# A change to a kernel

A Trainium2 kernel in Tile. Each change is traced through the code before it is run; then its result is given, and at the end why.

## The inputs

From the reference program:

~~~python
D_MODEL = 2048
BATCH = 1
SEQ = 256
DEPTH = 1
MIX_WIDTH = D_MODEL
DIFF_WIDTH = MIX_WIDTH // 2
MLA_WIDTH = MIX_WIDTH - DIFF_WIDTH
DIFF_HEAD_DIM = 64
DIFF_V_DIM = 2 * DIFF_HEAD_DIM
DIFF_HEADS = DIFF_WIDTH // DIFF_V_DIM
DIFF_ROT_DIM = DIFF_HEAD_DIM // 4
ROPE_THETA = 500000.0
LAMBDA_INIT_STD = 0.1
MLA_V_DIM = 128
MLA_HEADS = MLA_WIDTH // MLA_V_DIM
MLA_NOPE_DIM = 128
MLA_ROPE_DIM = 64
MLA_ROPE_THETA = 10000.0
Q_LORA_RANK = D_MODEL // 4
KV_LORA_RANK = D_MODEL // 8
D_FF = 4 * D_MODEL
Q_BLOCK = 128
NORM_EPS = 1e-6
N_MOD = 6
DIFF_Q_COLS = DIFF_HEADS * 2 * DIFF_HEAD_DIM
DIFF_K_COLS = DIFF_HEADS * 2 * DIFF_HEAD_DIM
DIFF_V_COLS = DIFF_HEADS * DIFF_V_DIM
IN_COLS = DIFF_Q_COLS + DIFF_K_COLS + DIFF_V_COLS + Q_LORA_RANK + KV_LORA_RANK + MLA_ROPE_DIM
HEAD_DIM = 64
A_Q_HEADS = 12
A_KV_HEADS = 4
A_GROUP = A_Q_HEADS // A_KV_HEADS
WINDOW = 128
BLOCK = 128
B_HEADS = 12
C_HEADS = 4
C_HEAD_DIM = 128
MEM_TOKENS = 256
N_BRANCHES = 3
EPS = 1e-6
def setup_inputs(seed=0):
    out = dict(first_inputs(seed))
    for name, value in second_inputs(seed + 1).items():
        if name != "x":
            out[name + "_2"] = value
    return out
def setup_inputs(seed=0):
    import zlib
    import numpy as np
    out = dict(_drawn_inputs(seed))
    spreads = {}
    factors = {'g_norm_mix': 8.0,
     'lambda_q1': 46.634,
     'lambda_k1': 64.0,
     'lambda_q2': 8.0,
     'lambda_k2': 8.0,
     'g_diff_sub': 7.286,
     'g_q_a': 8.0,
     'g_kv_a': 8.0,
     'g_norm_ffn': 3.498,
     'g_final': 2.795,
     'norm_gain_2': 7.348,
     'mem_norm_gain_2': 8.0,
     'q_gain_a_2': 8.0,
     'k_gain_a_2': 8.0,
     'sinks_a_2': 64.0,
     'q_gain_b_2': 8.0,
     'k_gain_b_2': 8.0,
     'q_gain_c_2': 8.0,
     'k_gain_c_2': 8.0}
    for name, (base, spread) in spreads.items():
        noise = np.random.default_rng([zlib.crc32(name.encode()), seed]).standard_normal(out[name].shape)
        drawn = base * np.exp(spread * noise) if base else spread * noise
        out[name] = __import__('jax').numpy.asarray(drawn.astype(out[name].dtype))
    for name, factor in factors.items():
        out[name] = (out[name] * factor).astype(out[name].dtype)
    return out
~~~

## The kernel

This version passes the check below. Parts that the changes do not touch are left out, as marked.

~~~python
import math
from contextlib import ExitStack
import numpy as np
import concourse.bass as bass
import concourse.tile as tile
from concourse import mybir
from concourse._compat import with_exitstack
F32 = mybir.dt.float32
F32R = mybir.dt.float32r
I32 = mybir.dt.int32
AF = mybir.ActivationFunctionType
ALU = mybir.AluOpType
AX = mybir.AxisListType
P = 128
T = 256
D = 2048
KT = D // P
EPS = 1e-6
BIG = 1e30
LAMBDA_INIT = 0.8 - 0.6 * float(np.exp(-0.3 * 0))
MLA_H, DIFF_H = 8, 8
A_ORDER = [0, 3, 1, 4, 2, 5, 6, 9, 7, 10, 8, 11]
NG = 4
GK = KT // NG
W_IN_STRIPS = [(512, 2), (320, 2)] + [(512, 2)] * 6
W2_STRIPS = [(512, 2), (512, 2), (268, 2), (512, 2), (512, 2), (512, 2), (384, 2), (384, 2), (512, 2)]
SMALL = {}
_off = 0
for _n, _w in [
    ("c", 16), ("g_mix", 16), ("g_ffn", 16), ("g_final", 16), ("g_norm2", 16), ("g_mem", 16),
    ("b_ada", 96), ("g_q_a", 4), ("g_kv_a", 2), ("g_diff", 1), ("qga", 1), ("kga", 1), ("qgb", 1),
    ("kgb", 1), ("qgc", 1), ("kgc", 1), ("sinks", 12), ("b_forget", 12), ("lam", 256),
]:
    SMALL[_n] = (_off, _w)
    _off += _w
NSMALL = _off
CONST = {}
# ... lines 38 to 41 left out
NCONST = _off
def slopes():
    return [float(np.float32(2.0) ** np.float32(-8.0 * h / 12.0)) for h in range(1, 13)]
@with_exitstack
def block_kernel(ctx: ExitStack, tc: tile.TileContext, I: dict, out: bass.AP):
    nc = tc.nc
    PSUM = bass.MemoryType.PSUM
    cp = ctx.enter_context(tc.tile_pool(name="cp", bufs=1))
    ring = ctx.enter_context(tc.tile_pool(name="ring", bufs=1))
    up = ctx.enter_context(tc.tile_pool(name="up", bufs=1))
    tp = ctx.enter_context(tc.tile_pool(name="tp", bufs=1))
    pp = ctx.enter_context(tc.tile_pool(name="pp", bufs=1, space=PSUM))
    uid = [0]
    def nm(s):
        uid[0] += 1
        return f"{s}_{uid[0]}"
    def raw_t():
        return ring.tile([P, 1024], F32, tag="raw", bufs=6, name=nm("raw"))
    def U(shape=(P, 512), dt=F32, s="u"):
        return up.tile(list(shape), dt, tag="u", bufs=47, name=nm(s))
    def small(w, s="s"):
        return tp.tile([P, w], F32, tag="small", bufs=16, name=nm(s), padded_shape=[P, 64])
    def tmp(shape=(P, 256), s="t", bufs=5):
        return tp.tile(list(shape), F32, tag="tmp", bufs=bufs, name=nm(s))
    def att(shape=(P, 512), s="a"):
        return U(shape, F32, s)
    def ps_mm():
        return pp.tile([P, 512], F32, tag="mm", bufs=4, name=nm("mm"))
    def ps_sc():
        return pp.tile([P, 512], F32, tag="sc", bufs=2, name=nm("sc"))
    def ps_tp():
        return pp.tile([P, 512], F32, tag="tp", bufs=2, name=nm("tp"))
    consts = cp.tile([P, NCONST], F32, name="consts")
    smalls = cp.tile([P, NSMALL], F32, name="smalls")
    nc.sync.dma_start(smalls, I["smalls"])
    nc.sync.dma_start(consts, I["consts"])
    def C(n):
        o, w = CONST[n]
        return consts[:, o:o + w]
    def S(n, i=None):
        o, w = SMALL[n]
        return smalls[:, o:o + w] if i is None else smalls[:, o + i:o + i + 1]
    ident = C("ident")
    ones = cp.tile([P, P], F32, name="ones")
    nc.gpsimd.memset(ones, 1.0)
    neghalf = cp.tile([P, 32], F32, name="neghalf")
    nc.gpsimd.memset(neghalf, -0.5)
    def act(out_, in_, func=AF.Copy, **kw):
        return nc.scalar.activation(out_, in_, func, **kw)
    def ts(out_, in_, s1, op0, s2=None, op1=None, eng=None, **kw):
        eng = eng or nc.vector
        if op1 is None:
            return eng.tensor_scalar(out_, in_, s1, None, op0, **kw)
        return eng.tensor_scalar(out_, in_, s1, s2, op0, op1, **kw)
    def tt(out_, a, b, op, eng=None):
        return (eng or nc.vector).tensor_tensor(out_, a, b, op)
    def stt(out_, a, s, b, op0, op1, eng=None):
        return (eng or nc.vector).scalar_tensor_tensor(out_, a, s, b, op0, op1)
    def f(ap):
        return ap.bitcast(F32)
    def split(act_t, v):
        act(act_t[:, 0:T], v)
        tt(act_t[:, T:2 * T], v, f(act_t[:, 0:T]), ALU.subtract)
    def load_w(src, w):
        raw = raw_t()
        nc.sync.dma_start(raw[:, :w], src)
        hi = ring.tile([P, 1024], F32R, tag="hi", bufs=4, name=nm("hi"))
        act(hi[:, :w], raw[:, :w])
        lo = ring.tile([P, 1024], F32R, tag="lo", bufs=4, name=nm("lo"))
        tt(lo[:, :w], raw[:, :w], f(hi[:, :w]), ALU.subtract)
        return hi, lo
    def mm(o, a, b, start, stop, **kw):
        return nc.tensor.matmul(o, a, b, start=start, stop=stop, **kw)
    def tr(o, i):
        return nc.tensor.transpose(o, i, ident)
    def ws_mm(ps, wh, wl, a, start, stop):
        mm(ps[:, 0:512], wh, a, start, stop)
        mm(ps[:, 0:T], wl, a[:, 0:T], False, stop, skip_group_check=True)
    RATE_MEM, RATE_IN, RATE_IN3, RATE_ATT, RATE_OUT, RATE_FF = 1.0, 1.0, 0.7, 2.0, 0.9, 0.8
    ACC_POOL = True
    def ws_job(chunks, acts):
        ps = ps_mm()
        n = len(acts)
        k = 0
        for src in chunks:
            kc = min(8, n - k)
            hi, lo = load_w(src, kc * P)
            for j in range(kc):
                ws_mm(ps, hi[:, j * P:(j + 1) * P], lo[:, j * P:(j + 1) * P], acts[k], k == 0, k == n - 1)
                k += 1
        return ps
    def halves(ps, out_):
        t = tmp(s="hv")
        act(t, ps[:, T:2 * T])
        tt(out_, ps[:, 0:T], t, ALU.add)
    def xs_strip(srcs, kpc, n, acts, rate=0.0):
        ps = [ps_mm(), ps_mm()]
        last = len(acts) - 1
        k = 0
        for src in srcs:
            hi, lo = load_w(src, kpc * n)
            pump(rate)
            for j in range(kpc):
                wh, wl = hi[:, j * n:(j + 1) * n], lo[:, j * n:(j + 1) * n]
                a = acts[k]
                for t in range(2):
                    ah, al = a[:, t * P:(t + 1) * P], a[:, T + t * P:T + (t + 1) * P]
                    mm(ps[t][:, :n], ah, wh, k == 0, False)
                    mm(ps[t][:, :n], ah, wl, False, False)
                    mm(ps[t][:, :n], al, wh, False, k == last)
                k += 1
        return ps
    def rsqrt(out_, ssq, n, w):
        ts(out_, ssq, 1.0 / n, ALU.mult, EPS, ALU.add, eng=nc.gpsimd)
        tt(out_, out_, neghalf[:, :w], ALU.pow, eng=nc.gpsimd)
    def rstd_b(acc, n=D):
        return bcast(rstd_cols(acc, n))
    def sums(acc):
        ps = ps_tp()
        for t in range(2):
            mm(ps[:, t:t + 1], acc[:, t * P:(t + 1) * P], ones[:, 0:1], True, True)
        o = cp.tile([P, 2], F32, name=nm("cols"))
        nc.vector.tensor_copy(o, ps[:, 0:2])
        return o
    def rstd_cols(acc, n=D):
        o = sums(acc)
        rsqrt(o, o, n, 2)
        return o
    def bcast(cols):
        ps = ps_tp()
        for t in range(2):
            mm(ps[:, t * P:(t + 1) * P], cols[:, t:t + 1].to_broadcast([P, P]), ident, True, True)
        o = tp.tile([P, T], F32, tag="rstdb", bufs=2, name=nm("rstdb"))
        act(o, ps[:, :T])
        return o
    silu = cp.tile([P, 16], F32, name="silu")
    act(silu, S("c"), AF.Exp, scale=-1.0)
    ts(silu, silu, 1.0, ALU.add)
    nc.vector.reciprocal(silu, silu)
    tt(silu, silu, S("c"), ALU.mult)
    B0 = SMALL["b_ada"][0]
    def gemv(srcs, w):
        acc = None
        for k in range(KT):
            raw = ring.tile([P, 1024], F32, tag="mraw", bufs=4, name=nm("mraw"))
            nc.sync.dma_start(raw[:, :w], srcs[k])
            if k == 0:
                acc = raw
                ts(acc[:, :w], raw[:, :w], silu[:, 0:1], ALU.mult)
            else:
                stt(acc[:, :w], raw[:, :w], silu[:, k:k + 1], acc[:, :w], ALU.mult, ALU.add)
            if k < KT - 1:
                yield
        ps = ps_tp()
        for i in range(w // P):
            mm(ps[:, i:i + 1], acc[:, i * P:(i + 1) * P], ones[:, 0:1], True, True)
        return ps
    def mod_pair(which, g, gain):
        ps = yield from gemv([I["wada_p"][which, g, k] for k in range(KT)], 2 * GK * P)
        o = cp.tile([P, 2 * GK], F32, name=nm("modc"))
        b = B0 + 48 * which + g * GK
        tt(o[:, :GK], ps[:, :GK], smalls[:, b:b + GK], ALU.add)
        tt(o[:, GK:], ps[:, GK:2 * GK], smalls[:, b + 16:b + 16 + GK], ALU.add)
        o1 = SMALL[gain][0] + g * GK
        stt(o[:, GK:], o[:, GK:], 1.0, smalls[:, o1:o1 + GK], ALU.add, ALU.mult)
        mods[which, g] = o
        yield
    def mod_gate(which):
        o = cp.tile([P, 16], F32, name=nm("gate"))
        b = B0 + 48 * which + 32
        for h in range(2):
            ps = yield from gemv([I["wada_g"][which, h, k] for k in range(KT)], 1024)
            tt(o[:, 8 * h:8 * h + 8], ps[:, :8], smalls[:, b + 8 * h:b + 8 * h + 8], ALU.add)
            if h == 0:
                yield
        gates[which] = o
        yield
    mods, gates = {}, {}
    bgq = [mod_pair(0, g, "g_mix") for g in range(NG)] + [mod_gate(0)]
    bgq += [mod_pair(1, g, "g_ffn") for g in range(NG)] + [mod_gate(1)]
    credit = [0.0]
    def step():
        while bgq:
            try:
                next(bgq[0])
                return
            except StopIteration:
                bgq.pop(0)
    def pump(n):
        credit[0] += n
        while credit[0] >= 1.0:
            credit[0] -= 1.0
            step()
    def need(d, key):
        while key not in d:
            step()
        return d[key]
    def qk_norm(src, w, d):
        nh = w // d
        sq = att(s="sq")
        act(sq[:, :w], src, AF.Square)
        ss = small(nh)
        nc.vector.tensor_reduce(ss, sq[:, :w].rearrange("p (h d) -> p h d", d=d), AX.X, ALU.add)
        rsqrt(ss, ss, d, nh)
        o = U(s="qn")
        tt(o[:, :w].rearrange("p (h d) -> p h d", d=d), src.rearrange("p (h d) -> p h d", d=d),
           ss.unsqueeze(2).to_broadcast([P, nh, d]), ALU.mult)
        return o
    def to_fm(srcs, c0, gain):
        ps = ps_tp()
        for b in range(2):
            for t in range(2):
                tr(ps[:, b * T + t * P:b * T + (t + 1) * P], srcs[t][:, c0 + b * P:c0 + (b + 1) * P])
        o = U(s="fm")
        if gain is None:
            act(o, ps)
        else:
            act(o, ps, AF.Copy, scale=gain)
        return o
    memacc = tmp(s="memacc")
    macts = []
    for q in range(4):
        raw = raw_t()
        nc.sync.dma_start(raw, I["memT"][q])
        sq = raw_t()
        act(sq, raw, AF.Square)
        for j in range(4):
            k = 4 * q + j
            a = U(dt=F32R, s="mact")
            act(a[:, 0:T], raw[:, j * T:(j + 1) * T], AF.Copy, scale=S("g_mem", k))
            stt(a[:, T:], raw[:, j * T:(j + 1) * T], S("g_mem", k), f(a[:, 0:T]), ALU.mult, ALU.subtract)
            macts.append(a)
            if k == 0:
                nc.gpsimd.tensor_copy(memacc, sq[:, 0:T])
            else:
                tt(memacc, memacc, sq[:, j * T:(j + 1) * T], ALU.add, eng=nc.gpsimd)
    memr = rstd_cols(memacc)
    mk_n, mv = [], []
    for s in range(2):
        ps = xs_strip([I["wmem"][s, i] for i in range(8)], 2, 512, macts, RATE_MEM)
        for t in range(2):
            o = U(s="mkv")
            ts(o, ps[t], memr[:, t:t + 1], ALU.mult)
            if s == 0:
                mk_n.append(qk_norm(o, 512, P))
            else:
                mv.append(o)
        if s == 0:
            xT = cp.tile([P, KT, T], F32, name="xT")
            acc = tmp(s="xacc")
            for q in range(4):
                nc.sync.dma_start(xT[:, 4 * q:4 * q + 4, :], I["xT"][q].rearrange("p (k t) -> p k t", t=T))
                sq = raw_t()
                act(sq, xT[:, 4 * q:4 * q + 4, :].rearrange("p k t -> p (k t)"), AF.Square)
                for j in range(4):
                    if q + j == 0:
                        nc.gpsimd.tensor_copy(acc, sq[:, 0:T])
                    else:
                        tt(acc, acc, sq[:, j * T:(j + 1) * T], ALU.add, eng=nc.gpsimd)
            rb = rstd_b(acc)
    mkT = [to_fm(mk_n, 0, S("kgc")), to_fm(mk_n, 256, S("kgc"))]
    posi = cp.tile([P, 2], I32, name="posi")
    nc.sync.dma_start(posi, I["pos"])
    posf = cp.tile([P, 2], F32, name="posf")
    nc.vector.tensor_copy(posf, posi)
    cosT = cp.tile([P, 2, 40], F32, name="cosT")
    sinT = cp.tile([P, 2, 40], F32, name="sinT")
    TWO_PI = 2.0 * math.pi
# ... lines 310 to 312 left out
    MAGIC = 1.5 * 2**23
    PIF = 3.1415925
    ang = small(40)
    for t in range(2):
        ts(ang, C("inv"), posf[:, t:t + 1], ALU.mult)
        for dst, ph in ((sinT, 0.0), (cosT, 0.25)):
# ... lines 319 to 328 left out
            act(dst[:, t, :], r, AF.Sin)
    def rope(x3, nh, half, t, c0, eng):
        x1, x2 = x3[:, :, 0:half], x3[:, :, half:2 * half]
        cb = cosT[:, t, c0:c0 + half].unsqueeze(1).to_broadcast([P, nh, half])
        sb = sinT[:, t, c0:c0 + half].unsqueeze(1).to_broadcast([P, nh, half])
        w = nh * half
        ta, tb = tmp(s="ra"), tmp(s="rb")
        a3 = ta[:, :w].rearrange("p (h d) -> p h d", d=half)
        b3 = tb[:, :w].rearrange("p (h d) -> p h d", d=half)
        tt(a3, x1, sb, ALU.mult, eng)
        tt(b3, x2, sb, ALU.mult, eng)
        tt(x1, x1, cb, ALU.mult, eng)
        tt(x1, x1, b3, ALU.subtract, eng)
        tt(x2, x2, cb, ALU.mult, eng)
        tt(x2, x2, a3, ALU.add, eng)
    lam = cp.tile([P, 1], F32, name="lam")
    le = small(2)
    o0, _ = SMALL["lam"]
    for i in range(2):
        lp = small(64)
        tt(lp, smalls[:, o0 + 128 * i:o0 + 128 * i + 64], smalls[:, o0 + 128 * i + 64:o0 + 128 * i + 128], ALU.mult)
        nc.vector.tensor_reduce(le[:, i:i + 1], lp, AX.X, ALU.add)
    act(le, le, AF.Exp)
    tt(lam, le[:, 1:2], le[:, 0:1], ALU.subtract)
    ts(lam, lam, -LAMBDA_INIT, ALU.add)
    gdiff = cp.tile([P, 1], F32, name="gdiff")
    ts(gdiff, S("g_diff"), 1.0 - LAMBDA_INIT, ALU.mult)
    def mod_act(k, col, j, rb):
        t = tmp(s="ma")
        stt(t, xT[:, k, :], col[:, GK + j:GK + j + 1], rb, ALU.mult, ALU.mult)
        a = U(dt=F32R, s="hact")
        act(a[:, 0:T], t, AF.Identity, bias=col[:, j:j + 1])
        stt(a[:, T:], t, col[:, j:j + 1], f(a[:, 0:T]), ALU.add, ALU.subtract)
        return a
    proj = {}
    def in_strip(g, s, acts, rate):
        n, kpc = W_IN_STRIPS[s]
        src = I["win"] if n == 512 else I["win_b"]
        si = s if s < 1 else (0 if s == 1 else s - 1)
        ps = xs_strip([src[si, (g * GK) // kpc + i] for i in range(GK // kpc)], kpc, n, acts, rate)
        for t in range(2):
            if g == 0:
                proj[s, t] = U(s="proj")
                act(proj[s, t][:, :n], ps[t][:, :n])
            elif g < NG - 1 and ACC_POOL:
                e = U(s="pacc")
                act(e[:, :n], ps[t][:, :n])
                tt(proj[s, t][:, :n], e[:, :n], proj[s, t][:, :n], ALU.add, eng=nc.gpsimd)
            else:
                tt(proj[s, t][:, :n], ps[t][:, :n], proj[s, t][:, :n], ALU.add)
    for g in range(NG):
        col = need(mods, (0, g))
        acts = [mod_act(g * GK + j, col, j, rb) for j in range(GK)]
        for s in range(8 if g < NG - 1 else 2):
            in_strip(g, s, acts, RATE_IN if g < NG - 1 else RATE_IN3)
    cq_s = small(4)
    for t in range(2):
        for i, (s, w) in enumerate(((0, 512), (1, 256))):
            sq = att(s="sql")
            act(sq[:, :w], proj[s, t][:, :w], AF.Square, accum_out=cq_s[:, 2 * i + t:2 * i + t + 1])
    rsqrt(cq_s[:, 0:2], cq_s[:, 0:2], 512, 2)
    rsqrt(cq_s[:, 2:4], cq_s[:, 2:4], 256, 2)
    krd = []
    for t in range(2):
        ts(proj[0, t], proj[0, t], cq_s[:, t:t + 1], ALU.mult)
        ts(proj[1, t][:, :256], proj[1, t][:, :256], cq_s[:, 2 + t:3 + t], ALU.mult)
        kp = proj[1, t][:, 256:320].rearrange("p (h d) -> p h d", d=64)
        rope(kp, 1, 32, t, 0, nc.gpsimd)
        kr = tmp((P, 128), s="krd")
# ... lines 398 to 400 left out
    def lat_act(s, k, gcol):
        ps = ps_tp()
        for t in range(2):
            tr(ps[:, t * P:(t + 1) * P], proj[s, t][:, k * P:(k + 1) * P])
        a = U(dt=F32R, s="lact")
        act(a[:, 0:T], ps[:, :T], AF.Copy, scale=gcol)
        stt(a[:, T:], ps[:, :T], gcol, f(a[:, 0:T]), ALU.mult, ALU.subtract)
        return a
    ckv = [lat_act(1, k, S("g_kv_a", k)) for k in range(2)]
    cq = [lat_act(0, k, S("g_q_a", k)) for k in range(4)]
    ps = ps_tp()
# ... lines 412 to 415 left out
    ps = xs_strip([I["wqb_r"][i] for i in range(2)], 2, 512, cq)
# ... lines 417 to 423 left out
    def kn_chunk(h2):
        khi, klo = load_w(I["wkvb_k"][h2], 1024)
        for i in range(4):
            h = 4 * h2 + i
            if i % 2 == 0:
                kk = U(s="knT")
            ps = ps_mm()
            for k in range(2):
                c = (i * 2 + k) * P
                ws_mm(ps, khi[:, c:c + P], klo[:, c:c + P], ckv[k], k == 0, k == 1)
            knT[h] = kk[:, (i % 2) * T:(i % 2) * T + T]
            halves(ps, knT[h])
    def qn_chunk(h2):
        qhi, qlo = load_w(I["wqb_n"][h2], 1024)
        qq = U(s="qnT")
        for i in range(2):
            h = 2 * h2 + i
            ps = ps_mm()
            for k in range(4):
                c = (i * 4 + k) * P
                ws_mm(ps, qhi[:, c:c + P], qlo[:, c:c + P], cq[k], k == 0, k == 3)
            qnT[h] = qq[:, i * T:i * T + T]
            halves(ps, qnT[h])
    vm = []
    def v_chunk(s):
        ps = xs_strip([I["wkvb_v"][s]], 2, 512, ckv)
        vs = []
        for t in range(2):
            o = U(s="vm")
            act(o, ps[t])
            vs.append(o)
        vm.append(vs)
# ... lines 456 to 463 left out
    qn_chunk(3)
    def exps(sc, scale):
        m = small(2)
        nc.vector.tensor_reduce(m, sc.rearrange("p (q k) -> p q k", k=T), AX.X, ALU.max, negate=True)
        ts(m, m, scale, ALU.mult)
        e = att(s="e")
        sm = small(2)
        for q in range(2):
            act(e[:, q * T:(q + 1) * T], sc[:, q * T:(q + 1) * T], AF.Exp, scale=scale, bias=m[:, q:q + 1],
                accum_out=sm[:, q:q + 1])
        nc.vector.reciprocal(sm, sm)
        return e, sm
    def pT(e, evac):
        ps = ps_tp()
        for k in range(2):
            for q in range(2):
                tr(ps[:, k * T + q * P:k * T + (q + 1) * P], e[:, q * T + k * P:q * T + (k + 1) * P])
        o = att(s="pT")
        evac(o, ps)
        return o
    def full_att(parts, scale, v, vc):
        sc = ps_sc()
        for q in range(2):
            for i, (qT, kT) in enumerate(parts):
                mm(sc[:, q * T:(q + 1) * T], qT[:, q * P:(q + 1) * P], kT, i == 0, i == len(parts) - 1)
        e, r = exps(sc, scale)
        for q in range(2):
            ts(e[:, q * T:(q + 1) * T], e[:, q * T:(q + 1) * T], r[:, q:q + 1], ALU.mult)
        pt = pT(e, act)
        o = ps_tp()
        for k in range(2):
            mm(o[:, :T], v[k][:, vc:vc + P], pt[:, k * T:(k + 1) * T], k == 0, k == 1)
        return o
    mix = [None] * 16
    def mla_head(h):
        r0 = 64 * (h % 2)
        qr_ = qrT[h // 4][r0:r0 + 64, ((h // 2) % 2) * T:((h // 2) % 2) * T + T]
        o = full_att([(qnT[h], knT[h]), (qr_, krT[r0:r0 + 64, :])], 192 ** -0.5, vm[h // 4], (h % 4) * P)
        a = U(dt=F32R, s="mix")
        split(a, o[:, :T])
        mix[8 + h] = a
        pump(RATE_ATT)
    dqT, dkT = {}, {}
    def diff_prep(s0, dst, s):
        for t in range(2):
            rope(proj[s0 + s, t].rearrange("p (h d) -> p h d", d=64), 8, 8, t, 32, nc.vector)
        src = [proj[s0 + s, 0], proj[s0 + s, 1]]
        for b in range(2):
            o = to_fm(src, 256 * b, None)
            for i in range(2):
                dst[4 * s + 2 * b + i] = o[:, i * T:(i + 1) * T]
    def diff_head(h):
        es = []
        for c in range(2):
            sc = ps_sc()
            for q in range(2):
                mm(sc[:, q * T:(q + 1) * T], dqT[h][64 * c:64 * c + 64, q * P:(q + 1) * P],
                   dkT[h][64 * c:64 * c + 64, :], True, True)
            es.append(exps(sc, 64 ** -0.5))
        (e0, r0), (e1, r1) = es
# ... lines 524 to 529 left out
        ps = ps_tp()
# ... lines 531 to 538 left out
        ss = small(2)
        sq = tmp(s="sqd")
# ... lines 541 to 545 left out
        ps = ps_tp()
# ... lines 547 to 552 left out
        pump(RATE_ATT)
    def resid(ps, gate, k):
        stt(xT[:, k, :], ps[:, 0:T], gate[:, k:k + 1], xT[:, k, :], ALU.mult, ALU.add)
        stt(xT[:, k, :], ps[:, T:2 * T], gate[:, k:k + 1], xT[:, k, :], ALU.mult, ALU.add)
    def sumsq(acc, src, k, scale=None):
        if k == 0:
            act(acc, src, AF.Square, **({} if scale is None else {"scale": scale}))
        else:
            t = tmp(s="sqs")
            act(t, src, AF.Square, **({} if scale is None else {"scale": scale}))
            tt(acc, acc, t, ALU.add, eng=nc.gpsimd)
    for h in range(MLA_H):
        mla_head(h)
    for s in (2, 4, 3, 5, 6, 7):
        in_strip(NG - 1, s, acts, RATE_IN3)
    diff_prep(2, dqT, 0)
    diff_prep(4, dkT, 0)
    diff_prep(2, dqT, 1)
    diff_prep(4, dkT, 1)
    for h in range(DIFF_H):
        diff_head(h)
    gate_m = need(gates, 0)
    for nb in range(16):
        ps = ws_job([I["wout"][nb, 1]], mix[8:])
        resid(ps, gate_m, nb)
        pump(RATE_OUT)
    acc = tp.tile([P, T], F32, tag="accs", bufs=2, name="acc1")
    for nb in range(16):
        ps = ws_job([I["wout"][nb, 0]], mix[:8])
        resid(ps, gate_m, nb)
        sumsq(acc, xT[:, nb, :], nb)
        pump(RATE_OUT)
    rb = rstd_b(acc)
    acts = []
    def need_f(g):
        col = need(mods, (1, g))
        return [mod_act(g * GK + j, col, j, rb) for j in range(GK)]
    for g in range(2):
        acts += need_f(g)
    part = {}
    for nb in range(32):
        ps = ws_job([I["wff1"][nb, 0]], acts)
        if nb % 2 == 0:
            pq = U(s="part")
        part[nb] = pq[:, (nb % 2) * T:(nb % 2) * T + T]
        halves(ps, part[nb])
        pump(RATE_FF)
    for g in range(2, 4):
        acts += need_f(g)
    acc1 = tp.tile([P, T], F32, tag="accs", bufs=2, name="acc2")
    acc2 = tp.tile([P, T], F32, tag="accs", bufs=2, name="acc3")
    gg = cp.tile([P, 16], F32, name="gg")
    tt(gg, S("g_final"), S("g_norm2"), ALU.mult)
    for q in range(4):
        aa = []
        for nb in range(16):
# ... lines 609 to 625 left out
        for nb in range(16):
# ... lines 627 to 632 left out
    r2 = cp.tile([P, 2], F32, name="r2")
# ... lines 634 to 636 left out
    tt(r2, r2, r1, ALU.mult)
    rb1, rb12 = bcast(r1), bcast(r2)
    hn = []
    for k in range(KT):
        t = tmp(s="hn")
        stt(t, xT[:, k, :], gg[:, k:k + 1], rb12, ALU.mult, ALU.mult)
        a = U(dt=F32R, s="hn")
        split(a, t)
        hn.append(a)
    for k in range(KT):
        stt(xT[:, k, :], xT[:, k, :], S("g_final", k), rb1, ALU.mult, ALU.mult)
    def strip2(s):
        n, kpc = W2_STRIPS[s]
        key, i = {512: ("w2a", [0, 1, 3, 4, 5, 8]), 268: ("w2b", [2]), 384: ("w2c", [6, 7])}[n]
        i = i.index(s)
        return xs_strip([I[key][i, c] for c in range(8)], kpc, n, hn)
    def win_norm(s):
        ps = strip2(s)
        return [qk_norm(ps[t], 512, 64) for t in range(2)]
    qa0 = win_norm(0)
    qa1 = win_norm(1)
    qaT = [to_fm(qa0, 0, S("qga")), to_fm(qa0, 256, S("qga")), to_fm(qa1, 0, S("qga"))]
    kaT = to_fm(qa1, 256, S("kga"))
    ps = strip2(2)
    va, fb = [], []
    fb = cp.tile([P, 2, 12], F32, name="fb")
    for t in range(2):
        o = U(s="va")
        act(o[:, :256], ps[t][:, :256])
        va.append(o)
        tt(fb[:, t, :], ps[t][:, 256:268], S("b_forget"), ALU.add)
    def tri_scores(qT, kT):
        sc = ps_sc()
        mm(sc[:, 0:P], qT[:, 0:P], kT[:, 0:P], True, False)
        mm(sc[:, P:3 * P], qT[:, P:2 * P], kT, False, False, skip_group_check=True)
        return sc
    def tri_pv(e, v, vc, o, r0):
        ps = ps_tp()
        for b in range(3):
            tr(ps[:, b * P:(b + 1) * P], e[:, b * P:(b + 1) * P])
        pt = att(s="pt3")
        act(pt[:, 0:3 * P], ps[:, 0:3 * P])
        mm(o[r0:r0 + 64, 0:T], v[0][:, vc:vc + 64], pt[:, 0:T], True, True)
        mm(o[r0:r0 + 64, P:T], v[1][:, vc:vc + 64], pt[:, T:3 * P], False, True, skip_group_check=True)
    ps = strip2(8)
    qc = [qk_norm(ps[t], 512, P) for t in range(2)]
    qcT = [to_fm(qc, 0, S("qgc")), to_fm(qc, 256, S("qgc"))]
    SEG = ((0, P), (P, 3 * P))
    SL = slopes()
# ... lines 686 to 724 left out
    lf = cp.tile([P, 2, 12], F32, name="lf")
# ... lines 726 to 737 left out
    ps = ps_tp()
    mm(ps[:, 0:12], tri, lf[:, 0, :], True, True)
    mm(ps[:, 16:28], ones, lf[:, 0, :], True, False)
    mm(ps[:, 16:28], tri, lf[:, 1, :], False, True)
    cq8 = cp.tile([P, 2, 12], F32, name="cq8")
    for t in range(2):
        ts(cq8[:, t, :], ps[:, 16 * t:16 * t + 12], 1.0 / sc64, ALU.mult)
    ps = ps_tp()
    mm(ps[:12, 0:P], lf[:, 0, :], tri, True, True)
    mm(ps[:12, P:T], lf[:, 0, :], ones, True, False)
    mm(ps[:12, P:T], lf[:, 1, :], tri, False, True)
    ckT = cp.tile([12, T], F32, name="ckT")
    ts(ckT, ps[:12, 0:T], -1.0 / sc64, ALU.mult)
    qb0, qb1, qb2 = win_norm(3), win_norm(4), win_norm(5)
    qbT = [to_fm(qb0, 0, S("qgb")), to_fm(qb0, 256, S("qgb")), to_fm(qb1, 0, S("qgb"))]
    kbT = [to_fm(qb1, 256, S("kgb")), to_fm(qb2, 0, S("kgb")), to_fm(qb2, 256, S("kgb"))]
    vb = [[], []]
    for s in range(2):
        ps = strip2(6 + s)
        for t in range(2):
            o = U(s="vb")
            act(o[:, :384], ps[t][:, :384])
            vb[s].append(o)
    for pr in range(6):
        o = ps_tp()
        for i in range(2):
# ... lines 764 to 775 left out
            for q, (a0, a1) in enumerate(SEG):
                stt(e[:, a0:a1], sc[:, a0:a1], cq8[:, q, h:h + 1], C("mask")[:, a0:a1], ALU.add, ALU.add)
                nc.vector.tensor_reduce(m[:, q:q + 1], e[:, a0:a1], AX.X, ALU.max)
            ts(m, m, -sc64, ALU.mult)
            for q, (a0, a1) in enumerate(SEG):
                act(e[:, a0:a1], e[:, a0:a1], AF.Exp, scale=sc64, bias=m[:, q:q + 1], accum_out=sm[:, q:q + 1])
            nc.vector.reciprocal(sm, sm)
            for q, (a0, a1) in enumerate(SEG):
                ts(e[:, a0:a1], e[:, a0:a1], sm[:, q:q + 1], ALU.mult)
            tri_pv(e, vb[h // 6], (h % 6) * 64, o, r0)
        if pr % 2 == 0:
            yy = U(s="yo")
        yo[6 + pr] = yy
        act(yy[:, (pr % 2) * T:(pr % 2) * T + T], o[:, :T])
    zt = {}
    for nb in range(16):
        ps = ws_job([I["wz"][nb, 0], I["wz"][nb, 1]], hn)
        if nb % 2 == 0:
# ... lines 794 to 806 left out
    yt = []
    BR = ((0, 6), (6, 12), (12, 16))
    for nb in range(16):
        gs = []
        for b in range(3):
            ps = ws_job([I["wg"][nb, b, 0], I["wg"][nb, b, 1]], hn)
            g = tp.tile([P, T], F32, tag="g", bufs=3, name=nm("g"))
# ... lines 814 to 816 left out
        whl = [load_w(I["wbr"][nb, c], 1024) for c in range(2)]
        for b, (k0, k1) in enumerate(BR):
            ps = ps_mm()
            for k in range(k0, k1):
                hi, lo = whl[k // 8]
                c = (k % 8) * P
                ws_mm(ps, hi[:, c:c + P], lo[:, c:c + P], ya[k], k == k0, k == k1 - 1)
            u = tmp(s="ub")
            halves(ps, u)
            tt(gs[b], gs[b], u, ALU.mult)
            if b:
                tt(gs[0], gs[0], gs[b], ALU.add)
        a = U(dt=F32R, s="yt")
        split(a, gs[0])
        yt.append(a)
    for nb in range(16):
        ps = ws_job([I["wout2"][nb, 0], I["wout2"][nb, 1]], yt)
        o = tmp(s="out")
        tt(o, ps[:, 0:T], xT[:, nb, :], ALU.add)
        tt(o, ps[:, T:2 * T], o, ALU.add)
        nc.sync.dma_start(out[nb], o)
def _ws(w):
    k, n = w.shape
    kc = min(8, k // P)
    return np.ascontiguousarray(
        w.reshape(k // (kc * P), kc, P, n // P, P).transpose(3, 0, 2, 1, 4).reshape(n // P, k // (kc * P), P, kc * P))
def _xs(w, n, kpc):
    k, nn = w.shape
    return np.ascontiguousarray(
        w.reshape(k // (kpc * P), kpc, P, nn // n, n).transpose(3, 0, 2, 1, 4).reshape(nn // n, k // (kpc * P), P, kpc * n))
def _cols(v):
    return np.asarray(v).reshape(-1, P).T
def _rep(v):
    v = np.asarray(v).reshape(1, -1)
    return np.broadcast_to(v, (P, v.shape[1]))
def _fm(x):
    return np.ascontiguousarray(x.T.reshape(4, 4, P, T).transpose(0, 2, 1, 3).reshape(4, P, 4 * T))
def _constants():
    c = np.zeros((P, NCONST), np.float32)
    def put(n, v):
        o, w = CONST[n]
        c[:, o:o + w] = v
    put("ident", np.eye(P))
    i = np.arange(P)
    put("tri", (i[:, None] <= i[None, :]))
    d = (i[:, None] - i[None, :]).astype(np.float32)
    cur = np.where(d >= 0, d, BIG)
    prev = np.where(d + P < P, d + P, BIG)
    put("rel", np.concatenate([cur, prev, cur], 1))
    m = np.where(d >= 0, 0.0, -BIG)
    put("mask", np.concatenate([m, np.zeros_like(m), m], 1))
    f32 = np.float32
    def inv(dim, theta):
        e = np.arange(0, dim, 2, dtype=f32) / f32(dim)
        return (f32(1.0) / np.power(f32(theta), e).astype(f32)).astype(f32)
    put("inv", np.concatenate([inv(64, 10000.0), inv(16, 500000.0)])[None, :])
    return c
def pack(i):
    g = {k: np.asarray(v) for k, v in i.items()}
    A = {}
    sm = np.zeros((P, NSMALL), np.float32)
    def put(n, v):
        o, w = SMALL[n]
        sm[:, o:o + w] = v
# ... lines 881 to 889 left out
    put("g_diff", _cols(g["g_diff_sub"][0]))
    for n, s in (("qga", "q_gain_a_2"), ("kga", "k_gain_a_2"), ("qgb", "q_gain_b_2"), ("kgb", "k_gain_b_2")):
        put(n, np.concatenate([g[s][0], g[s][0]])[:, None])
    put("qgc", _cols(g["q_gain_c_2"][0]))
    put("kgc", _cols(g["k_gain_c_2"][0]))
# ... lines 895 to 897 left out
    A["smalls"] = sm
    A["consts"] = _constants()
    A["pos"] = np.ascontiguousarray(g["positions"][0].reshape(2, P).T)
    A["xT"] = _fm(g["x"][0])
    A["memT"] = _fm(g["mem_2"][0])
    wa = g["w_ada"][0].reshape(KT, P, 6, D)
    pair = wa.reshape(KT, P, 2, 3, NG, GK * P)[:, :, :, 0:2]
    A["wada_p"] = np.ascontiguousarray(pair.transpose(2, 4, 0, 1, 3, 5).reshape(2, NG, KT, P, 2 * GK * P))
    gate = wa.reshape(KT, P, 2, 3, 2, 1024)[:, :, :, 2]
    A["wada_g"] = np.ascontiguousarray(gate.transpose(2, 3, 0, 1, 4))
    wi = g["w_in"][0]
    A["win"] = _xs(np.concatenate([wi[:, 3072:3584], wi[:, :3072]], 1), 512, 2)
    A["win_b"] = _xs(wi[:, 3584:3904], 320, 2)
    wq = g["w_q_b"][0].reshape(512, MLA_H, 192)
    A["wqb_n"] = np.ascontiguousarray(
        wq[:, :, :128].reshape(4, P, 4, 2, P).transpose(2, 1, 3, 0, 4).reshape(4, P, 1024))
    A["wqb_r"] = _xs(wq[:, :, 128:].reshape(512, 512), 512, 2)[0]
    wk = g["w_kv_b"][0].reshape(256, MLA_H, 256)
    A["wkvb_k"] = np.ascontiguousarray(
        wk[:, :, :128].reshape(2, P, 2, 4, P).transpose(2, 1, 3, 0, 4).reshape(2, P, 1024))
    A["wkvb_v"] = _xs(wk[:, :, 128:].reshape(256, 1024), 512, 2)[:, 0]
# ... lines 919 to 926 left out
    qa, ka, va, za, qb, kb, vb, zb, fb, qc, zc, gl = seg
    def perm(w, axis):
        s = list(w.shape)
        s[axis:axis + 1] = [12, 64]
        return np.take(w.reshape(s), A_ORDER, axis=axis).reshape(w.shape)
# ... lines 932 to 939 left out
def build(shapes):
    import concourse.bacc as bacc
    nc = bacc.Bacc("TRN2", target_bir_lowering=False, num_devices=1)
    I = {}
    for n, (shape, dt) in shapes.items():
        I[n] = nc.dram_tensor(f"in_{n}", shape, dt, kind="ExternalInput").ap()
    out = nc.dram_tensor("out", (16, P, T), F32, kind="ExternalOutput").ap()
    with tile.TileContext(nc) as tc:
        block_kernel(tc, I, out)
    return nc
def kernel(**inputs):
    from concourse.bass_utils import run_bass_kernel_spmd
    A = pack(inputs)
    nc = build({n: (a.shape, mybir.dt.from_np(a.dtype)) for n, a in A.items()})
    r = run_bass_kernel_spmd(nc, [{f"in_{n}": a for n, a in A.items()}], core_ids=[0])
    o = r.results[0]["out"]
    return np.ascontiguousarray(o.reshape(D, T).T).reshape(1, T, D)
~~~

## The check

Each version is built for the chip and then run in the instruction-level simulator with its race detector on. The run must end, and the outputs must be finite and agree with the reference within bounds. A version can fail by a data race, a semaphore race, a deadlock, NaN or inf, wrong values, a read of memory that it has not written, or a refusal by the build. The simulator fills memory that was never written with NaN and refuses most reads of bytes that still belong to an earlier tile. Tile gives a tile its slot at its first write; tiles of one tag take their slots in the order in which the code first writes them, while other ready work may be reordered; a deadlock over slots is found when the kernel is built.

## Change 1, to the kernel above

~~~diff
--- before.py
+++ after.py
@@ -20,8 +20,8 @@
 LAMBDA_INIT = 0.8 - 0.6 * float(np.exp(-0.3 * 0))
 MLA_H, DIFF_H = 8, 8
 A_ORDER = [0, 3, 1, 4, 2, 5, 6, 9, 7, 10, 8, 11]
-NG = 4
-GK = KT // NG
+GKS = (4, 4)
+NGS = (KT // GKS[0], KT // GKS[1])
 W_IN_STRIPS = [(512, 2), (320, 2)] + [(512, 2)] * 6
 W2_STRIPS = [(512, 2), (512, 2), (268, 2), (512, 2), (512, 2), (512, 2), (384, 2), (384, 2), (512, 2)]
 SMALL = {}
@@ -52,19 +52,20 @@
     tp = ctx.enter_context(tc.tile_pool(name="tp", bufs=1))
     pp = ctx.enter_context(tc.tile_pool(name="pp", bufs=1, space=PSUM))
     uid = [0]
+    NU, NATT = 41, 6
     def nm(s):
         uid[0] += 1
         return f"{s}_{uid[0]}"
     def raw_t():
         return ring.tile([P, 1024], F32, tag="raw", bufs=6, name=nm("raw"))
     def U(shape=(P, 512), dt=F32, s="u"):
-        return up.tile(list(shape), dt, tag="u", bufs=47, name=nm(s))
+        return up.tile(list(shape), dt, tag="u", bufs=NU, name=nm(s))
     def small(w, s="s"):
         return tp.tile([P, w], F32, tag="small", bufs=16, name=nm(s), padded_shape=[P, 64])
     def tmp(shape=(P, 256), s="t", bufs=5):
         return tp.tile(list(shape), F32, tag="tmp", bufs=bufs, name=nm(s))
     def att(shape=(P, 512), s="a"):
-        return U(shape, F32, s)
+        return up.tile(list(shape), F32, tag="att", bufs=NATT, name=nm(s))
     def ps_mm():
         return pp.tile([P, 512], F32, tag="mm", bufs=4, name=nm("mm"))
     def ps_sc():
@@ -74,7 +75,6 @@
     consts = cp.tile([P, NCONST], F32, name="consts")
     smalls = cp.tile([P, NSMALL], F32, name="smalls")
     nc.sync.dma_start(smalls, I["smalls"])
-    nc.sync.dma_start(consts, I["consts"])
     def C(n):
         o, w = CONST[n]
         return consts[:, o:o + w]
@@ -118,7 +118,8 @@
         mm(ps[:, 0:512], wh, a, start, stop)
         mm(ps[:, 0:T], wl, a[:, 0:T], False, stop, skip_group_check=True)
     RATE_MEM, RATE_IN, RATE_IN3, RATE_ATT, RATE_OUT, RATE_FF = 1.0, 1.0, 0.7, 2.0, 0.9, 0.8
-    ACC_POOL = True
+    GATE_ENG = None
+    ACC_DVE = []
     def ws_job(chunks, acts):
         ps = ps_mm()
         n = len(acts)
@@ -180,24 +181,29 @@
     nc.vector.reciprocal(silu, silu)
     tt(silu, silu, S("c"), ALU.mult)
     B0 = SMALL["b_ada"][0]
-    def gemv(srcs, w):
+    def gemv(srcs, w, eng=None):
         acc = None
-        for k in range(KT):
+        kpc = 1024 // w
+        for i, src in enumerate(srcs):
             raw = ring.tile([P, 1024], F32, tag="mraw", bufs=4, name=nm("mraw"))
-            nc.sync.dma_start(raw[:, :w], srcs[k])
-            if k == 0:
-                acc = raw
-                ts(acc[:, :w], raw[:, :w], silu[:, 0:1], ALU.mult)
-            else:
-                stt(acc[:, :w], raw[:, :w], silu[:, k:k + 1], acc[:, :w], ALU.mult, ALU.add)
-            if k < KT - 1:
+            nc.sync.dma_start(raw, src)
+            for j in range(kpc):
+                k = i * kpc + j
+                cur = raw[:, j * w:(j + 1) * w]
+                if k == 0:
+                    acc = cur
+                    ts(acc, cur, silu[:, 0:1], ALU.mult, eng=eng)
+                else:
+                    stt(acc, cur, silu[:, k:k + 1], acc, ALU.mult, ALU.add, eng=eng)
+            if i < len(srcs) - 1:
                 yield
         ps = ps_tp()
         for i in range(w // P):
             mm(ps[:, i:i + 1], acc[:, i * P:(i + 1) * P], ones[:, 0:1], True, True)
         return ps
     def mod_pair(which, g, gain):
-        ps = yield from gemv([I["wada_p"][which, g, k] for k in range(KT)], 2 * GK * P)
+        GK = GKS[which]
+        ps = yield from gemv([I["wada_p%d" % which][g, k] for k in range(4 * GK)], 2 * GK * P)
         o = cp.tile([P, 2 * GK], F32, name=nm("modc"))
         b = B0 + 48 * which + g * GK
         tt(o[:, :GK], ps[:, :GK], smalls[:, b:b + GK], ALU.add)
@@ -210,15 +216,15 @@
         o = cp.tile([P, 16], F32, name=nm("gate"))
         b = B0 + 48 * which + 32
         for h in range(2):
-            ps = yield from gemv([I["wada_g"][which, h, k] for k in range(KT)], 1024)
+            ps = yield from gemv([I["wada_g"][which, h, k] for k in range(KT)], 1024, GATE_ENG)
             tt(o[:, 8 * h:8 * h + 8], ps[:, :8], smalls[:, b + 8 * h:b + 8 * h + 8], ALU.add)
             if h == 0:
                 yield
         gates[which] = o
         yield
     mods, gates = {}, {}
-    bgq = [mod_pair(0, g, "g_mix") for g in range(NG)] + [mod_gate(0)]
-    bgq += [mod_pair(1, g, "g_ffn") for g in range(NG)] + [mod_gate(1)]
+    bgq = [mod_pair(0, g, "g_mix") for g in range(NGS[0])] + [mod_gate(0)]
+    bgq += [mod_pair(1, g, "g_ffn") for g in range(NGS[1])] + [mod_gate(1)]
     credit = [0.0]
     def step():
         while bgq:
@@ -238,12 +244,11 @@
         return d[key]
     def qk_norm(src, w, d):
         nh = w // d
-        sq = att(s="sq")
-        act(sq[:, :w], src, AF.Square)
+        o = U(s="qn")
+        act(o[:, :w], src, AF.Square)
         ss = small(nh)
-        nc.vector.tensor_reduce(ss, sq[:, :w].rearrange("p (h d) -> p h d", d=d), AX.X, ALU.add)
+        nc.vector.tensor_reduce(ss, o[:, :w].rearrange("p (h d) -> p h d", d=d), AX.X, ALU.add)
         rsqrt(ss, ss, d, nh)
-        o = U(s="qn")
         tt(o[:, :w].rearrange("p (h d) -> p h d", d=d), src.rearrange("p (h d) -> p h d", d=d),
            ss.unsqueeze(2).to_broadcast([P, nh, d]), ALU.mult)
         return o
@@ -258,23 +263,27 @@
         else:
             act(o, ps, AF.Copy, scale=gain)
         return o
+    def sq_acc(acc, src, first):
+        sq = att(s="sq2")
+        act(sq, src, AF.Square)
+        if first:
+            tt(acc, sq[:, 0:T], sq[:, T:2 * T], ALU.add, eng=nc.gpsimd)
+        else:
+            tt(acc, acc, sq[:, 0:T], ALU.add, eng=nc.gpsimd)
+            tt(acc, acc, sq[:, T:2 * T], ALU.add, eng=nc.gpsimd)
     memacc = tmp(s="memacc")
     macts = []
-    for q in range(4):
-        raw = raw_t()
+    for q in range(8):
+        raw = U(s="mem")
         nc.sync.dma_start(raw, I["memT"][q])
-        sq = raw_t()
-        act(sq, raw, AF.Square)
-        for j in range(4):
-            k = 4 * q + j
+        for j in range(2):
+            k = 2 * q + j
             a = U(dt=F32R, s="mact")
             act(a[:, 0:T], raw[:, j * T:(j + 1) * T], AF.Copy, scale=S("g_mem", k))
             stt(a[:, T:], raw[:, j * T:(j + 1) * T], S("g_mem", k), f(a[:, 0:T]), ALU.mult, ALU.subtract)
             macts.append(a)
-            if k == 0:
-                nc.gpsimd.tensor_copy(memacc, sq[:, 0:T])
-            else:
-                tt(memacc, memacc, sq[:, j * T:(j + 1) * T], ALU.add, eng=nc.gpsimd)
+        sq_acc(memacc, raw, q == 0)
+    nc.sync.dma_start(consts, I["consts"])
     memr = rstd_cols(memacc)
     mk_n, mv = [], []
     for s in range(2):
@@ -291,13 +300,9 @@
             acc = tmp(s="xacc")
             for q in range(4):
                 nc.sync.dma_start(xT[:, 4 * q:4 * q + 4, :], I["xT"][q].rearrange("p (k t) -> p k t", t=T))
-                sq = raw_t()
-                act(sq, xT[:, 4 * q:4 * q + 4, :].rearrange("p k t -> p (k t)"), AF.Square)
-                for j in range(4):
-                    if q + j == 0:
-                        nc.gpsimd.tensor_copy(acc, sq[:, 0:T])
-                    else:
-                        tt(acc, acc, sq[:, j * T:(j + 1) * T], ALU.add, eng=nc.gpsimd)
+                for j in range(2):
+                    k = 4 * q + 2 * j
+                    sq_acc(acc, xT[:, k:k + 2, :].rearrange("p k t -> p (k t)"), k == 0)
             rb = rstd_b(acc)
     mkT = [to_fm(mk_n, 0, S("kgc")), to_fm(mk_n, 256, S("kgc"))]
     posi = cp.tile([P, 2], I32, name="posi")
@@ -355,7 +360,8 @@
     ts(gdiff, S("g_diff"), 1.0 - LAMBDA_INIT, ALU.mult)
     def mod_act(k, col, j, rb):
         t = tmp(s="ma")
-        stt(t, xT[:, k, :], col[:, GK + j:GK + j + 1], rb, ALU.mult, ALU.mult)
+        gk = col.shape[1] // 2
+        stt(t, xT[:, k, :], col[:, gk + j:gk + j + 1], rb, ALU.mult, ALU.mult)
         a = U(dt=F32R, s="hact")
         act(a[:, 0:T], t, AF.Identity, bias=col[:, j:j + 1])
         stt(a[:, T:], t, col[:, j:j + 1], f(a[:, 0:T]), ALU.add, ALU.subtract)
@@ -365,22 +371,23 @@
         n, kpc = W_IN_STRIPS[s]
         src = I["win"] if n == 512 else I["win_b"]
         si = s if s < 1 else (0 if s == 1 else s - 1)
-        ps = xs_strip([src[si, (g * GK) // kpc + i] for i in range(GK // kpc)], kpc, n, acts, rate)
+        ps = xs_strip([src[si, (g * GKS[0]) // kpc + i] for i in range(GKS[0] // kpc)], kpc, n, acts, rate)
         for t in range(2):
             if g == 0:
                 proj[s, t] = U(s="proj")
                 act(proj[s, t][:, :n], ps[t][:, :n])
-            elif g < NG - 1 and ACC_POOL:
-                e = U(s="pacc")
+            elif g < NGS[0] - 1 and (s, t) not in ACC_DVE:
+                e = att(s="pacc")
                 act(e[:, :n], ps[t][:, :n])
                 tt(proj[s, t][:, :n], e[:, :n], proj[s, t][:, :n], ALU.add, eng=nc.gpsimd)
             else:
                 tt(proj[s, t][:, :n], ps[t][:, :n], proj[s, t][:, :n], ALU.add)
-    for g in range(NG):
+    LAST = NGS[0] - 1
+    for g in range(LAST + 1):
         col = need(mods, (0, g))
-        acts = [mod_act(g * GK + j, col, j, rb) for j in range(GK)]
-        for s in range(8 if g < NG - 1 else 2):
-            in_strip(g, s, acts, RATE_IN if g < NG - 1 else RATE_IN3)
+        acts = [mod_act(g * GKS[0] + j, col, j, rb) for j in range(GKS[0])]
+        for s in range(8 if g < LAST else 2):
+            in_strip(g, s, acts, RATE_IN if g < LAST else RATE_IN3)
     cq_s = small(4)
     for t in range(2):
         for i, (s, w) in enumerate(((0, 512), (1, 256))):
@@ -488,7 +495,7 @@
                 mm(sc[:, q * T:(q + 1) * T], qT[:, q * P:(q + 1) * P], kT, i == 0, i == len(parts) - 1)
         e, r = exps(sc, scale)
         for q in range(2):
-            ts(e[:, q * T:(q + 1) * T], e[:, q * T:(q + 1) * T], r[:, q:q + 1], ALU.mult)
+            act(e[:, q * T:(q + 1) * T], e[:, q * T:(q + 1) * T], AF.Copy, scale=r[:, q:q + 1])
         pt = pT(e, act)
         o = ps_tp()
         for k in range(2):
@@ -506,7 +513,7 @@
     dqT, dkT = {}, {}
     def diff_prep(s0, dst, s):
         for t in range(2):
-            rope(proj[s0 + s, t].rearrange("p (h d) -> p h d", d=64), 8, 8, t, 32, nc.vector)
+            rope(proj[s0 + s, t].rearrange("p (h d) -> p h d", d=64), 8, 8, t, 32, nc.gpsimd)
         src = [proj[s0 + s, 0], proj[s0 + s, 1]]
         for b in range(2):
             o = to_fm(src, 256 * b, None)
@@ -564,7 +571,7 @@
     for h in range(MLA_H):
         mla_head(h)
     for s in (2, 4, 3, 5, 6, 7):
-        in_strip(NG - 1, s, acts, RATE_IN3)
+        in_strip(LAST, s, acts, RATE_IN3)
     diff_prep(2, dqT, 0)
     diff_prep(4, dkT, 0)
     diff_prep(2, dqT, 1)
@@ -574,7 +581,10 @@
     gate_m = need(gates, 0)
     for nb in range(16):
         ps = ws_job([I["wout"][nb, 1]], mix[8:])
-        resid(ps, gate_m, nb)
+        for i in range(2):
+            t = tmp(s="rs")
+            act(t, ps[:, i * T:(i + 1) * T], AF.Copy, scale=gate_m[:, nb:nb + 1])
+            tt(xT[:, nb, :], xT[:, nb, :], t, ALU.add, eng=nc.gpsimd)
         pump(RATE_OUT)
     acc = tp.tile([P, T], F32, tag="accs", bufs=2, name="acc1")
     for nb in range(16):
@@ -586,7 +596,7 @@
     acts = []
     def need_f(g):
         col = need(mods, (1, g))
-        return [mod_act(g * GK + j, col, j, rb) for j in range(GK)]
+        return [mod_act(g * GKS[1] + j, col, j, rb) for j in range(GKS[1])]
     for g in range(2):
         acts += need_f(g)
     part = {}
@@ -643,8 +653,6 @@
         a = U(dt=F32R, s="hn")
         split(a, t)
         hn.append(a)
-    for k in range(KT):
-        stt(xT[:, k, :], xT[:, k, :], S("g_final", k), rb1, ALU.mult, ALU.mult)
     def strip2(s):
         n, kpc = W2_STRIPS[s]
         key, i = {512: ("w2a", [0, 1, 3, 4, 5, 8]), 268: ("w2b", [2]), 384: ("w2c", [6, 7])}[n]
@@ -653,17 +661,17 @@
     def win_norm(s):
         ps = strip2(s)
         return [qk_norm(ps[t], 512, 64) for t in range(2)]
-    qa0 = win_norm(0)
-    qa1 = win_norm(1)
-    qaT = [to_fm(qa0, 0, S("qga")), to_fm(qa0, 256, S("qga")), to_fm(qa1, 0, S("qga"))]
-    kaT = to_fm(qa1, 256, S("kga"))
+    qa = win_norm(0)
+    qaT = [to_fm(qa, 0, S("qga")), to_fm(qa, 256, S("qga"))]
+    qa = win_norm(1)
+    qaT.append(to_fm(qa, 0, S("qga")))
+    kaT = to_fm(qa, 256, S("kga"))
     ps = strip2(2)
-    va, fb = [], []
+    vv = U(s="va")
+    va = [vv[:, 0:T], vv[:, T:2 * T]]
     fb = cp.tile([P, 2, 12], F32, name="fb")
     for t in range(2):
-        o = U(s="va")
-        act(o[:, :256], ps[t][:, :256])
-        va.append(o)
+        act(va[t], ps[t][:, :256])
         tt(fb[:, t, :], ps[t][:, 256:268], S("b_forget"), ALU.add)
     def tri_scores(qT, kT):
         sc = ps_sc()
@@ -748,9 +756,13 @@
     mm(ps[:12, P:T], lf[:, 1, :], tri, False, True)
     ckT = cp.tile([12, T], F32, name="ckT")
     ts(ckT, ps[:12, 0:T], -1.0 / sc64, ALU.mult)
-    qb0, qb1, qb2 = win_norm(3), win_norm(4), win_norm(5)
-    qbT = [to_fm(qb0, 0, S("qgb")), to_fm(qb0, 256, S("qgb")), to_fm(qb1, 0, S("qgb"))]
-    kbT = [to_fm(qb1, 256, S("kgb")), to_fm(qb2, 0, S("kgb")), to_fm(qb2, 256, S("kgb"))]
+    qb = win_norm(3)
+    qbT = [to_fm(qb, 0, S("qgb")), to_fm(qb, 256, S("qgb"))]
+    qb = win_norm(4)
+    qbT.append(to_fm(qb, 0, S("qgb")))
+    kbT = [to_fm(qb, 256, S("kgb"))]
+    qb = win_norm(5)
+    kbT += [to_fm(qb, 0, S("kgb")), to_fm(qb, 256, S("kgb"))]
     vb = [[], []]
     for s in range(2):
         ps = strip2(6 + s)
@@ -787,6 +799,8 @@
             yy = U(s="yo")
         yo[6 + pr] = yy
         act(yy[:, (pr % 2) * T:(pr % 2) * T + T], o[:, :T])
+    for k in range(KT):
+        stt(xT[:, k, :], xT[:, k, :], S("g_final", k), rb1, ALU.mult, ALU.mult)
     zt = {}
     for nb in range(16):
         ps = ws_job([I["wz"][nb, 0], I["wz"][nb, 1]], hn)
@@ -826,7 +840,7 @@
             tt(gs[b], gs[b], u, ALU.mult)
             if b:
                 tt(gs[0], gs[0], gs[b], ALU.add)
-        a = U(dt=F32R, s="yt")
+        a = U(dt=F32R, s="yt") if nb < 9 or nb == 15 else up.tile([P, 512], F32R, tag="att", bufs=NATT, name=nm("yt"))
         split(a, gs[0])
         yt.append(a)
     for nb in range(16):
@@ -849,8 +863,8 @@
 def _rep(v):
     v = np.asarray(v).reshape(1, -1)
     return np.broadcast_to(v, (P, v.shape[1]))
-def _fm(x):
-    return np.ascontiguousarray(x.T.reshape(4, 4, P, T).transpose(0, 2, 1, 3).reshape(4, P, 4 * T))
+def _fm(x, n):
+    return np.ascontiguousarray(x.T.reshape(KT // n, n, P, T).transpose(0, 2, 1, 3).reshape(KT // n, P, n * T))
 def _constants():
     c = np.zeros((P, NCONST), np.float32)
     def put(n, v):
@@ -898,11 +912,13 @@
     A["smalls"] = sm
     A["consts"] = _constants()
     A["pos"] = np.ascontiguousarray(g["positions"][0].reshape(2, P).T)
-    A["xT"] = _fm(g["x"][0])
-    A["memT"] = _fm(g["mem_2"][0])
+    A["xT"] = _fm(g["x"][0], 4)
+    A["memT"] = _fm(g["mem_2"][0], 2)
     wa = g["w_ada"][0].reshape(KT, P, 6, D)
-    pair = wa.reshape(KT, P, 2, 3, NG, GK * P)[:, :, :, 0:2]
-    A["wada_p"] = np.ascontiguousarray(pair.transpose(2, 4, 0, 1, 3, 5).reshape(2, NG, KT, P, 2 * GK * P))
+    for which in range(2):
+        gk = GKS[which]
+        w = wa[:, :, 3 * which:3 * which + 2].reshape(4 * gk, KT // (4 * gk), P, 2, KT // gk, gk * P)
+        A["wada_p%d" % which] = np.ascontiguousarray(w.transpose(4, 0, 2, 1, 3, 5).reshape(KT // gk, 4 * gk, P, 1024))
     gate = wa.reshape(KT, P, 2, 3, 2, 1024)[:, :, :, 2]
     A["wada_g"] = np.ascontiguousarray(gate.transpose(2, 3, 0, 1, 4))
     wi = g["w_in"][0]
~~~

### Trace

1. The hunks in order.
   - Constants: `NG`, `GK` become `GKS = (4, 4)` and `NGS = (4, 4)`.
   - Tags: `u` goes from 47 slots to `NU` = 41. `att()` leaves `u` for a new tag `att` of 6.
   - The `consts` DMA moves after the memory loop.
   - `gemv`, `mod_pair`, `mod_gate`: chunked sources, optional engine, `wada_p0`/`wada_p1`.
   - `qk_norm`: squares go into `o`; the `sq` tile is gone.
   - `sq_acc`; memory loop of 8 trips with `U` tiles; x squares through `att`.
   - `mod_act`, `in_strip`, `need_f`: new group names; `pacc` goes to `att`.
   - `full_att` scaling goes to ScalarE; diff rope goes to gpsimd.
   - First residual loop: ScalarE into `tmp`, then a gpsimd add into `xT`.
   - The final `xT` scaling moves after the branch-B loop.
   - `win_norm` results are consumed sooner; `va` becomes halves of one tile.
   - `yt` 9 to 14 go to `att`; `_fm` and `pack` follow the new shapes.

2. Is the late `consts` load in time? `rstd_cols(memacc)` uses `ones` and `neghalf`, both memset. The first `ident` reader is `bcast`, inside the s = 0 trip after the moved DMA. The write comes first in the code, and Tile tracks the dependency.

3. Does `gemv` index correctly? With w = 1024, `kpc` = 1. Trips i = 0, 7, 15 give k = 0, 7, 15 and `cur = raw[:, 0:1024]`; `acc` is the first tile and stays live. `mod_pair` lists `4 * GK` = 16 sources. In `pack`, (16, 128, 2, 2048) becomes (16, 1, 128, 2, 4, 512), then (4, 16, 128, 1024), with shift columns before scale. Same bytes as before.

4. Memory loop: `_fm(..., 2)` gives (8, P, 512) and `raw` is 512 wide. Trip 0 has k = 0, 1 and trip 7 has k = 14, 15. `sq_acc` writes `acc` when first, from both halves, and adds afterwards. For `xT`, k = 0, 2, ... 14 covers 16 blocks. All gpsimd operands are in SBUF, so the PSUM prohibition does not apply.

5. `qk_norm` in place: Square writes `o`, the reduction reads it, then `tt` rewrites `o` from `src` and `ss`. `src` is untouched. The rewrite waits through `ss` and through the tracked read of `o`. Values hold.

6. New engine placements. `act(t, ps[...], AF.Copy, scale=gate_m[...])` is a PSUM read by ScalarE with a per-partition scale; the add on gpsimd has SBUF operands only. Diff rope reads `proj`, `cosT`, `sinT` and `tmp`, all SBUF. The GPSIMD cross-core warning in the Trainium skill concerns other cores' partitions; these operations stay on their own partitions.

7. Does the moved `xT` scaling lose anything? `hn` is built earlier from unscaled `xT`; the only later printed reader is the output loop, after the move. `rb1` is in tag `rstdb` with 2 slots, and no printed `bcast` follows that of `rb12`. `va` halves are 256 wide with columns up to 256, matching `tri_pv`'s slices.

8. `yt` count: `hn` 16, `ya` 16, and nine `yt` make 41, exactly `NU`. Trips 9 to 14 take six `att` slots. Trip 15 takes a `u` slot after the last `wg` jobs free `hn`. This fits.

9. Are 41 `u` slots enough elsewhere? In projection: `mv` 2, `mkT` 2, `proj` 16, two `acts` groups 8, total 28. MLA start: 4 + 12 `proj` + 4 `acts` + 2 + 1 rotary tiles + `knT` 4 + `qnT` 4 + `vm` 4 = 35 (the rotary count is inferred, those lines being left out). `mix` grows by one per head while `knT` and `qnT` lose one each per pair, so the total stays under 41. `diff_head` is partly left out and is not judged.

10. The feed-forward block. At q = 0 the live `u` tiles are:
    - `mkT` 2 and `mv` 2. `mkT` is made by `to_fm`, which uses `U`; the `mv` tiles are `U(s="mkv")`. The memory attention needs `qcT`, which is built only after this block.
    - `acts` 16. The first eight are still needed, because `part` covers `range(32)` chunk-0 products and 8192 / 128 = 64 blocks exist; blocks 32 to 63 come at q = 2, 3.
    - `part` 16: one `pq` for each pair of 32 blocks.

    That is 36 before any `aa`.

11. What does `aa` take? Lines 609 to 625 are left out, and the diff does not alter them (offset +10 on both sides). The structure fixes the need: 16 blocks per q feed the second loop over 16 output blocks. `ws_mm` reads `a[:, 0:512]`, so each block is a 512-wide hi/lo tile, 2 KiB. Sixteen take 32 KiB.

12. Could they lie outside `u`? Per partition in the passing code: `u` 94 KiB, `raw` 24, `hi` 16, `lo` 16, `mraw` 16, `xT` 16, which is 182 KiB. `small` 4, `tmp` 5, `accs` 2, `rstdb` 2, `g` 3 bring 198, and the constants several more. About 208 KiB are usable by the Trainium skill's SBUF page, so a separate 32 KiB does not fit. If they came through `att()`, they would now have 6 slots, which is worse.

13. Trips at q = 0, with one `aa` per block and one `pq` freed per finished pair:
    - nb = 0: 37.
    - nb = 1: 38, then one `pq` is freed.
    - nb = 7: 41, then one is freed.
    - nb = 8: 41.
    - nb = 9: 42 needed.
    - nb = 15: 45 needed.

    The old 47 slots cover 45; 41 do not cover trip 9.

14. Can any of the 41 be released to let trip 9 through? The `aa` tiles wait for the second loop, which needs all sixteen. The `acts` wait for q = 2, 3. The remaining `pq` tiles wait for later blocks, and the current one for this block. `mkT` and `mv` wait for the later branch. All those readers follow the blocked first write in tag order. Even at the end of the trips, 4 + 16 + 8 + 16 = 44 must be live. The six slots given to `att` cannot serve tag `u`. The wait closes on itself.

15. Weighing: steps 2 to 8 close. The shortage of step 13 occurs on every schedule and is found at build, before any value exists. What rests on inference is the left-out `aa` allocation, bounded by steps 11 and 12. The forecast is a deadlock over `u` slots in the feed-forward block at q = 0.

Verdict before the run: it deadlocks (chance of passing: 17 in 100).

### Result

The version deadlocked.

~~~text
DeadlockException: Deadlock detected!
Tile ffa_1476_6199 (needed by I-6200, InstActivation from kernel.py::90) is waiting for a slot of tag 'u' of pool 'up' (bufs=41); all of that tag's slots are held by ffa_1374_5750, ffa_1382_5785, ffa_1390_5820, ffa_1397_5852, ffa_1405_5887, ffa_1413_5922, ffa_1421_5957, ffa_1429_5992, ffa_1436_6024, ffa_1444_6059, ffa_1452_6094, ffa_1460_6129, ffa_1468_6164, fm_128_615, fm_130_622, hact_1130_4686, hact_1132_4691, hact_1134_4696, hact_1136_4701, hact_1138_4706, hact_1140_4711, hact_1142_4716, hact_1144_4721, hact_1353_5679, hact_1355_5684, hact_1357_5689, hact_1359_5694, hact_1361_5699, hact_13 [cut]
Tile hi_1543_6537 (needed by I-6538, InstActivation from kernel.py::90) is waiting for a slot of tag 'hi' of pool 'ring' (bufs=4); all of that tag's slots are held by hi_1518_6371, hi_1525_6418, hi_1532_6465, hi_1539_6512.
Tile raw_1563_6676 (needed by I-6677, InstDMACopy from kernel.py::107) is waiting for a slot of tag 'raw' of pool 'ring' (bufs=6); all of that tag's slots are held by raw_1542_6535, raw_1545_6557, raw_1549_6582, raw_1552_6604, raw_1556_6629, raw_1559_6651.
If the tiles on a line above must be live at the same time, raise bufs= for their tag or give some of them another tag.
  line 969, in kernel: nc = build({n: (a.shape, mybir.dt.from_np(a.dtype)) for n, a in A.items()})
  line 963, in build: with tile.TileContext(nc) as tc:
~~~

## Trying a fix

Steps 13 and 14 found this fault: `ffa_1476_6199` is the fourteenth `ffa` tile at q = 0, and all 41 `u` slots are held (the list is cut). A repair must supply four slots; `att`, likely idle here, can hold the last four `pq` without more SBUF.

~~~diff
--- before.py
+++ after.py
@@ -604,5 +604,5 @@
         ps = ws_job([I["wff1"][nb, 0]], acts)
         if nb % 2 == 0:
-            pq = U(s="part")
+            pq = U(s="part") if nb < 24 else att(s="part")
         part[nb] = pq[:, (nb % 2) * T:(nb % 2) * T + T]
         halves(ps, part[nb])
~~~

With 12 `pq` in `u`, trip nb = 15 needs at most 4 + 16 + 16 + 5 = 41 slots. The four `att` tiles end at q = 1, before the printed later `att` writes, and the total stays 47 tiles. The risks are a left-out line in this block that wants more than the two remaining `att` slots, the zero slack in `u`, and a hidden later shortage in branches A, B and C. Passing is the likelier end. Chance of passing: 82 in 100.

The patched version passed the check.

The run confirms that twelve `pq` in `u` and four in `att` clear the build and pass the check; it was not run on a chip. The patch cures the fault by lowering the demand on `u`, and keeps the 41 and 6 split. It gives up four idle `att` slots during the feed-forward block. "must supply four slots" is one too many: 44 tiles must be live against 41, so three suffice. That `att` is idle there, and that its four `pq` end at q = 1, was guessed from left-out lines.

## Why change 1 failed

The deciding rule is the slot limit of one tag, from the code's `bufs=NU` and the message: slots moved to `att` cannot serve `u`. The tiles of `u` that must be live together in the first `for q in range(4)` trip are 4 of `mkT` and `mv`, 16 `acts`, 8 `part` kept for the next q, and 16 blocks: 44. Before the change, `bufs=47` covered them. The patched version keeps four of those eight `part` tiles in `att`, which leaves 4 + 16 + 4 + 16 = 40 in `u`.

On a chip. The build stops while the instructions are being ordered, so no program exists and nothing reaches a chip.

The trace in hindsight. Step 14 decided it: "4 + 16 + 8 + 16 = 44 must be live" holds and exceeds 41. Its sentence "All those readers follow the blocked first write in tag order" is false for the `part` tiles: the message shows the `ffa` tiles of trips 9 to 12 placed, so reads of `part` did not have to wait behind trip 9. Step 15's "The shortage of step 13 occurs on every schedule" fails with it; only the 44 against 41 does.

Step 13 is false in "41 do not cover trip 9". The message shows 13 `ffa` tiles placed and the fourteenth, trip 13, waiting. The step freed each `part` pair only after that trip's `ffa` had its slot. Likely the reads for later trips ran ahead, leaving 8 `part` tiles, since 13 + 4 + 16 + 8 = 41. Its "nb = 15: 45 needed" is likewise one above the unavoidable 44.

Step 11 inferred the `aa` tiles from left-out lines, and step 12 argued that they sit in `u`; the name `ffa` waiting in tag `u` settles the tag. That sixteen of them are live together, and that eight `part` tiles stay for q = 1, still rests on left-out lines; the 13 placed `ffa` tiles and the patched run agree with it. The rotary count in step 9 and `ya` 16 in step 8 also rested on left-out lines. The patched version passed, so no second fault was hidden.

To carry over. When a change splits one tag's slots between two tags, recount the tiles of the remaining tag that must be live together at its fullest phase, including those held for a later trip of the loop. If the tiles that no order can free outnumber the slots, the build must deadlock. Reads may run ahead of a blocked first write, so a trip-by-trip peak above the slots does not show this by itself.
